# A change to a kernel

A Trainium2 kernel in raw Bass. Each change is traced through the code before it is run; then its result is given, and at the end why.

## The inputs

From the reference program:

~~~python
D_MODEL = 1024
BATCH = 1
SEQ = 512
DEPTH = 1
N_MEM = 256
D_MIX = D_MODEL
D_HYENA = D_MIX // 2
HYENA_GROUPS = 8
HYENA_ORDER = 2
D_MLSTM = D_MIX - D_HYENA
MLSTM_HEADS = 4
MLSTM_HEAD_DIM = D_MLSTM // MLSTM_HEADS
MLSTM_CHUNK = 64
FILTER_BANDS = 16
FILTER_EMB = 1 + 2 * FILTER_BANDS
FILTER_HIDDEN = 64
FILTER_DIRS = 2
FILTER_CH = HYENA_ORDER * FILTER_DIRS * D_HYENA
FILTER_OUT_SCALE = 0.05
DECAY_TARGET = 1e-2
SHORT_DECAY_PCT = 0.3
LONG_DECAY_PCT = 1.5
XATTN_HEADS = 4
XATTN_HEAD_DIM = D_MODEL // XATTN_HEADS
D_FF = 4 * D_MODEL
EPS = 1e-6
HY_COLS = (HYENA_ORDER + 1) * D_HYENA
ML_QK_COLS = 2 * D_MLSTM
ML_GATE_COLS = 4 * MLSTM_HEADS
D_IN_PROJ = HY_COLS + ML_QK_COLS + 2 * D_MLSTM + ML_GATE_COLS
DEPTH_2 = 2
CONV_WIDTH = 512
CONV_K = 3
SWA_HEADS = 8
SWA_KV_HEADS = 2
SWA_HEAD_DIM = 64
WINDOW = 128
SWA_BLOCK = 128
GLA_HEADS = 4
GLA_DK = 64
GLA_DV = 128
GLA_GATE_RANK = 16
GLA_GATE_TAU = 16.0
GLA_CHUNK = 64
MLA_HEADS = 4
MLA_Q_RANK = 256
MLA_NOPE = 64
def setup_inputs(seed=0):
    out = dict(first_inputs(seed))
    for name, value in second_inputs(seed + 1).items():
        if name != "x":
            out[name + "_2"] = value
    return out
def setup_inputs(seed=0):
    import zlib
    import numpy as np
    out = dict(_drawn_inputs(seed))
    spreads = {}
    factors = {'hy_filt_freq1': 8.0,
     'hy_filt_freq2': 8.0,
     'hy_norm_g': 4.785,
     'ml_conv_b': 5.215,
     'ml_norm_g': 4.918,
     'norm_x_g': 8.0,
     'norm_mem_g': 8.0,
     'norm_ff_g': 3.277,
     'ev_sinks_2': 8.0,
     'od_gla_b_gate_2': 7.186,
     'od_gla_norm_g_2': 8.0,
     'od_mla_q_norm_g_2': 8.0,
     'od_mla_kv_norm_g_2': 8.0}
    for name, (base, spread) in spreads.items():
        noise = np.random.default_rng([zlib.crc32(name.encode()), seed]).standard_normal(out[name].shape)
        drawn = base * np.exp(spread * noise) if base else spread * noise
        out[name] = jnp.asarray(drawn.astype(out[name].dtype))
    for name, factor in factors.items():
        out[name] = (out[name] * factor).astype(out[name].dtype)
    return out
~~~

## The kernel

This version passes the check below. Parts that the changes do not touch are left out, as marked.

~~~python
import math
from contextlib import ExitStack
import numpy as _np
import concourse.bass as bass
from concourse import mybir
P = 128
T = 512
D = 1024
KT = D // P
HALF = T // 2
HALVES = slice(0, HALF), slice(HALF, T)
N_MEM = 256
# ... lines 13 to 15 left out
PANEL_COLS = 256
PANEL = KT * PANEL_COLS
FF_GROUPS = 16
GLU_GROUPS = 11
ALPHA = 4.0 ** 0.25
# ... lines 21 to 44 left out
F16 = mybir.dt.float16
# ... lines 46 to 50 left out
        self.banks, self.done, self.free, self.n, self.at = banks, done, free, 0, {}
    def take(self, key):
        assert key not in self.at, key
        self.at[key] = self.n
# ... lines 55 to 69 left out
def build(nc, x_in, mem_in, weights, params, small_w, const, dft, y_out):
    with ExitStack() as ctx:
# ... lines 72 to 74 left out
        def sem(name):
            if name not in sems:
                sems[name] = ctx.enter_context(nc.semaphore(name))
            return sems[name]
# ... lines 79 to 83 left out
        G = Ring(psum_b + [psum_den], sem("g_done"), [sem(f"g_free{i}") for i in range(4)])
        X = sb("X", KT, T)
# ... lines 86 to 89 left out
        U16 = parts(U[:, :, :].rearrange("p a b -> p (a b)"), KT, T)
        MIX16 = parts(MIX[:, :, :].rearrange("p a b -> p (a b)"), KT, T)
        W = [sb(f"W{i}", PANEL) for i in range(2)]
        W_PARTS = sb("W_PARTS", 2, PANEL)
        W16 = W_PARTS[:, :, :].rearrange("p a b -> p (a b)").bitcast(F16).rearrange("p (s l c) -> p s l c", s=2, l=2)
# ... lines 95 to 97 left out
        RINV = sb("RINV", T)
# ... lines 99 to 103 left out
        ARENA_N = 20800
        ARENA = sb("ARENA", ARENA_N)
        def par(name, j=0, p=P):
            return PAR[0:p, PARAM[name][0] + j:PARAM[name][0] + j + 1]
# ... lines 108 to 163 left out
        QX = m.take(8, T)
# ... lines 165 to 171 left out
        GF = m.take(4, T)
        NT = Arena(8192).take(8, T)
        def panel_homes(region):
# ... lines 175 to 182 stand in the diff
        EV = m.take(12, T)
        QE16 = parts(m.take(4 * T), 4, T)
        KE16 = parts(m.take(T), 1, T)
# ... lines 186 to 205 left out
        CQ, CKV, KR = VML[:, 0:2, :], VML[:, 2:3, :], VML[:, 3:4, :]
# ... lines 207 to 211 left out
        AT = MIX[:, :, :].rearrange("p a b -> p (a b)")
# ... lines 213 to 236 left out
        def groups(b, heads, n):
# ... lines 238 to 257 left out
                self.high_steps = both + [(("high", c), tiles) for c, tiles in chunks]
# ... lines 259 to 262 left out
        NORMS = ("mix", "mem", "x", "ff", "final", "ln_mix0", "ln_ffn0", "ln_mix1", "ln_ffn1")
        NORMS_LN = NORMS[5:]
# ... lines 265 to 267 left out
        SUMMED = {"x": "out", "ff": "xo", "final": FF, "ln_mix0": "eo", "ln_ffn0": GLU0, "ln_mix1": "oo", "ln_ffn1": GLU1}
        HEAD = {"ff": ("ff", "up", 0), "final": "ea", "ln_mix0": ("glu0", "gate", 0), "ln_ffn0": "gqk", "ln_mix1": ("glu1", "gate", 0)}
        def head_panel(name, n):
            return panel_of[HEAD[name]] + n
        def sum_tile(name):
            return 1 if name in NORMS_LN else 0
        def x_tile(name, kt, half):
            source = SUMMED[name]
# ... lines 276 to 281 left out
        def _(pe):
# ... lines 283 to 288 left out
            def panel(home=None):
                g = len(released)
                if home is None:
                    home = regular[0] % 2
                    regular[0] += 1
                pe.wait_ge(sem("panel_low"), g + 1)
                home_of.append(home)
                earlier.append(last_in.get(home))
                last_in[home] = g
                released.append(None)
                return HOMES[home], g
# ... lines 300 to 335 left out
            def half_panels(names, keys, homes, rhs, wait=None, inside=None, after=None, between=None):
                ws = []
                for half in range(2):
                    for n in range(2):
# ... lines 340 to 344 left out
                        for pair in (((0, 1),) if wait and n == 0 else ((0,), (1,))):
                            banks = {m: reuse(A, keys[n](m, half)) for m in pair}
                            for kt in range(KT):
                                if wait and n == 0:
                                    wait(kt, half)
# ... lines 350 to 362 left out
            def project(name, tiles, rhs, first_wait=None, head=None, homes=None, tail=None, middle=None, first=0):
# ... lines 364 to 366 left out
                def halves(q0, **hooks):
                    half_panels([name] * 2, [lambda m, half, q=q0 + n: (name, 2 * q + m, half) for n in range(2)], rhs=rhs, **hooks)
                    tile_list[name].extend(((name, 2 * (q0 + n) + m, half), 2 * (q0 + n) + m, HALVES[half], None)
                                           for half in range(2) for n in range(2) for m in range(2))
                q = first
                if head:
                    halves(0, homes=homes, wait=low_halves(head), **second_sums(head))
                    q = 2
                while q < panels - (2 if tail else 0):
# ... lines 376 to 378 left out
                    wait = first_wait if q == 0 else None
                    for pair in (((0, 1),) if wait else ((0,), (1,))):
                        banks = {m: reuse(A, (name, 2 * q + m)) for m in pair}
                        for kt in range(KT):
                            if wait:
                                wait(kt)
# ... lines 385 to 389 left out
                        tile_list[name].extend(((name, 2 * q + m), 2 * q + m, slice(0, T), q if m else None) for m in pair)
                    released[g] = A.done, A.n
                    q += 1
# ... lines 393 to 399 stand in the diff
                    panel_of.setdefault(name, g)
                    w = w.rearrange("p l (k c) -> p l k c", k=KT)
                    for tt in range(row_tiles):
                        bank = reuse(A, (name, q, tt))
                        for kt in range(KT):
                            last = product(bank[:, 0:PANEL_COLS], lambda l: src[:, l, kt, tt * P:(tt + 1) * P],
# ... lines 406 to 415 left out
            def mean_sum(name, half):
                bank = reuse(B, ("mean", name, half))
                pe.wait_ge(sem("x_summed"), 2 * NORMS_LN.index(name) + half + 1)
                nc.tensor.matmul(bank[:, 0:HALF], ones, ROOT[:, HALVES[half]], start=True, stop=False)
                for kt in (KT - 2, KT - 1):
                    key = x_tile(name, kt, half)
                    pe.wait_ge(A.freed_sem(key), A.freed_at(key))
                    last = nc.tensor.matmul(bank[:, 0:HALF], ones, X[:, kt, HALVES[half]], start=False, stop=kt == KT - 1)
                last.then_inc(B.done, 1)
            def sums_between(name):
                def run(n):
                    if name in NORMS_LN and n == 0:
                        mean_sum(name, 0)
                    if n == sum_tile(name):
                        norm_sum(name, 0)
                return run
            def second_sums(name):
                if name in NORMS_LN:
# ... lines 434 to 440 stand in the diff
                data = ones_wide.bitcast(F16)[:, 0:T]
                for _ in range(n):
# ... lines 443 to 672 left out
            project_panel("km", 0, MEM16, N_MEM, first_wait=low_whole("mem"), home=IN_ARENA[0])
# ... lines 674 to 720 left out
            project("xo", 8, MIX16, first_wait=copied("ox"), tail="ff")
            def mlp(M):
                half_panels([(M.name,) + key for key in M.head],
                            [lambda m, half, key=key: (M.name,) + key + (m, half) for key in M.head], IN_ARENA, U16,
                            wait=low_halves(M.norm), **second_sums(M.norm))
                for key in M.later_ups:
                    w, g = panel()
# ... lines 728 to 733 left out
                        last.then_inc(A.done, 1)
                    released[g] = A.done, A.n
                kept = {}
# ... lines 737 to 743 stand in the diff
                def step_done(g, last):
                    steps_done[0] += 1
                    last.then_inc(sem(f"down_step_{M.name}"), 1)
                    released[g] = sem(f"down_step_{M.name}"), steps_done[0]
                banks = {}
                for n, (key, tiles) in enumerate(M.low_steps):
                    w, g = weights(key, tiles)
                    final = n == len(M.low_steps) - 1
                    for m in range(4):
                        if n == 0:
                            banks[m] = reuse(A, (M.name, "y", m))
                        for i, kt in enumerate(tiles):
                            if m == 0:
                                pe.wait_ge(sem(f"hidden_low_{M.name}"), kt + 1)
# ... lines 758 to 777 left out
                between = sums_between(M.next_norm)
# ... lines 779 to 845 left out
            project("eo", 8, MIX16, first_wait=lambda kt: (pe.wait_ge(sem("short_low"), kt + 1) if kt < 4 else copied("oe")(kt - 4)),
                    tail="ln_mix0")
# ... lines 848 to 886 left out
            def gla_outputs(t):
# ... lines 888 to 894 left out
                for hh in range(2):
                    h = 2 * t + hh
                    bank = reuse(A, ("go", h))
                    for b in range(4):
                        at = AT[:, at_base(hh, 2 * b):at_base(hh, 2 * b) + P * (b + 1)].rearrange("p (i c) -> p i c", i=2)
# ... lines 900 to 988 left out
            project("oo", 8, MIX16, first_wait=lambda kt: (pe.wait_ge(sem("gla_low"), kt + 1) if kt < 4 else copied("om")(kt - 4)),
                    tail="ln_mix1")
# ... lines 991 to 997 left out
        BIAS = {"ln_mix0": "mix_b0", "ln_ffn0": "ffn_b0", "ln_mix1": "mix_b1", "ln_ffn1": "ffn_b1"}
        GAIN = {"ln_mix0": "mix_g0", "ln_ffn0": "ffn_g0", "ln_mix1": "mix_g1", "ln_ffn1": "ffn_g1"}
        in_qk = lambda kt, half: QK[:, kt, HALVES[half]]
        in_qx = lambda kt, half: QX[:, kt, HALVES[half]]
        in_nt = lambda kt, half: NT[:, kt, HALVES[half]]
        in_x = lambda kt, half: X[:, kt, HALVES[half]]
        in_mem = lambda kt, half: MEM[:, kt, :]
        @block.scalar
        def _(act):
# ... lines 1007 to 1011 left out
            def squares(name, half, src, ready=None):
# ... lines 1013 to 1015 left out
                for kt in range(KT):
                    if ready:
                        ready(kt)
                    nc.scalar.activation(square_tile(kt), src(kt, half), ACT.Square).then_inc(sem("squared"), 1)
# ... lines 1020 to 1026 left out
            def split(g):
                act.wait_ge(landed[g % 2], 16 * (g // 2 + 1))
                if earlier[g] is not None:
                    act.wait_ge(*released[earlier[g]])
                nc.scalar.activation(HOMES[home_of[g]][:, 0, :], W[g % 2][:, :], ACT.Copy, scale=W_SCALE).then_inc(sem("panel_high"), 1)
            def used(name, n=0):
                split(panel_of[name] + n + 2)
            def high(ready, n, out, src, signal, bias=None):
                act.wait_ge(ready, n)
                if bias is None:
                    nc.scalar.activation(out, src, ACT.Copy).then_inc(sem(signal), 1)
                else:
                    nc.scalar.activation(out, src, ACT.Identity, bias=bias).then_inc(sem(signal), 1)
            def high_tile(name, half, kt, src, parts16):
                high(sem(f"gained_{name}"), 8 * half + kt + 1, parts16[:, 0, kt, HALVES[half]], src(kt, half), f"high_{name}")
            def norm(name, src, out, parts16, meanwhile):
# ... lines 1043 to 1050 stand in the diff
                    for kt in range(KT):
                        high_tile(name, half, kt, out, parts16)
            def copy_out(R, key, out, src, func=ACT.Copy, scale=1.0):
                when_done(act, R, key)
                nc.scalar.activation(out, src, func, scale=scale).then_inc(R.freed_sem(key), 1)
            def root_rows(name, out, n, R=B):
                key = ("ss", name)
                when_done(act, R, key)
                nc.scalar.activation(out, R.bank(key)[0:64, :], ACT.Sqrt, bias=EPS[0:64, 0:1], scale=1.0 / n).then_inc(R.freed_sem(key), 1)
# ... lines 1060 to 1110 left out
            def used_panels(M, keys):
                for key in keys:
                    split(panel_of[(M.name, key) if key in M.down_panels else (M.name,) + key] + 2)
            def mlp(M):
                if not M.gated:
                    first_tiles(M, 1, 0)
                split(head_panel(M.norm, 2))
                split(head_panel(M.norm, 3))
                for j in range(1 if M.gated else 2):
                    first_tiles(M, j, 1)
                    hidden_high(M, j)
                for j in range(1 if M.gated else 2, M.groups):
# ... lines 1123 to 1138 stand in the diff
                    for kt in range(KT):
# ... lines 1140 to 1147 stand in the diff
                            nc.scalar.activation(x, x, ACT.Identity, bias=bias).then_inc(sem(f"high_{name}"), 1)
            act.dma_start(PAR[:, :], params).then_inc(sem("params_landed"), 16)
            n_ones = CONST["ones"][1]
            act.wait_ge(sem("eps_set"), 2)
            root_table()
            squares("mix", 0, in_x, lambda kt: act.wait_ge(sem(f"x_landed0_{kt // 2}"), 16))
            root("mix", 0)
            split(0)
            for kt in range(KT):
                high_tile("mix", 0, kt, in_qk, U16)
            split(1)
# ... lines 1159 to 1172 left out
            def centre_tap(j):
                when_done(act, A, ("in", j))
                nc.scalar.activation(conv_tile(j), A.bank(("in", j))[:, :], ACT.Identity, bias=par("conv_b", j),
                                     scale=par("conv_w1", j)).then_inc(sem("centre_tap"), 1)
# ... lines 1177 to 1190 left out
            nc.scalar.activation(ROWS[0:64, 2, :], ROWS[0:64, 2, :], ACT.Ln, bias=1.0).then_inc(sem("softplus"), 1)
# ... lines 1192 to 1284 left out
            for ct in range(4):
                key = ("rn", "hy", ct)
                high(B.freed_sem(key), B.freed_at(key), MIX16[:, 0, ct, :], HY[:, ct, :], "hy_high")
# ... lines 1288 to 1308 left out
            def high_tiles(name, parts16, tiles):
                for key, j, cols, q in tiles:
                    when_done(act, A, key)
                    nc.scalar.activation(parts16(0, j)[:, cols], A.bank(key)[:, 0:cols.stop - cols.start], ACT.Copy, scale=DESCALE)\
                        .then_inc(sem(f"high_{name}"), 1)
# ... lines 1314 to 1361 left out
            def output_high(name, tiles, first):
                for j in range(tiles):
                    when_done(act, A, (name, j))
                    nc.scalar.activation(MIX16[:, 0, first + j, :], A.bank((name, j))[:, :], ACT.Copy).then_inc(sem(f"high_{name}"), 1)
            def used_all(name, panels):
# ... lines 1367 to 1373 stand in the diff
            def eq_high(q):
                high_tiles("eq", lambda l, j: QE16[:, l, j, :], [(("eq", j), j, slice(0, T), None) for j in (2 * q, 2 * q + 1)])
                used(("eq", q))
# ... lines 1377 to 1380 left out
            used_all("ea", 2)
# ... lines 1382 to 1398 left out
            row_copies(SWA, 2)
            row_copies(SWA, 3)
            for j in range(4):
# ... lines 1402 to 1408 stand in the diff
                for key, j, cols, q in tiles:
                    dest = GQ[:, j, cols] if j < 2 else GK[:, j - 2, cols]
                    copy_out(A, key, dest, A.bank(key)[:, 0:cols.stop - cols.start], scale=DESCALE * 64 ** -0.5 if j < 2 else DESCALE)
                    if q is not None:
                        used("gqk", q)
            layer_norm("ln_ffn0", lambda: gla_tiles(tile_list["gqk"][:2]))
            gla_tiles(tile_list["gqk"][2:4])
            used_all("gqk", 2)
# ... lines 1417 to 1429 left out
            for t in range(2):
                nc.scalar.activation(BC[:, t, :], BC[:, t, :], ACT.Ln, bias=1.0).then_inc(sem("gla_softplus"), 1)
# ... lines 1432 to 1453 left out
            for n in range(3):
                src, scale = (CQ[:, n, :], 1 / 16) if n < 2 else (CKV[:, 0, :], 128 ** -0.5)
                when_free(act, A, ("cq", min(n, 1)))
                nc.scalar.activation(OGL[:, 1 + n, :], src, ACT.Square, scale=scale).then_inc(sem("lat_squared"), 1)
# ... lines 1458 to 1465 left out
            nc.scalar.activation(ROOT[0:64, :], G.bank("lat_ss")[0:64, :], ACT.Sqrt, bias=EPS[0:64, 0:1]).then_inc(G.freed_sem("lat_ss"), 1)
# ... lines 1467 to 1475 left out
            for n in range(3):
                key = ("lat", n // 2)
                high(A.freed_sem(key), A.freed_at(key), LAT16[:, 0, n, :], CQN[:, n, :], "lat_high")
# ... lines 1479 to 1511 left out
            used(("gr", 1))
            row_copies(MLA, 3)
# ... lines 1514 to 1521 stand in the diff
        @block.vector
        def _(dve):
# ... lines 1524 to 1528 left out
            def inverse(name, half):
                when_free(dve, B, ("sum", name, half))
                link(nc.vector.reciprocal(RINV[:, HALVES[half]], ROOT[:, HALVES[half]]))
            def split(g):
                home = HOMES[home_of[g]]
                dve.wait_ge(sem("panel_high"), g + 1)
                nc.vector.scalar_tensor_tensor(out=home[:, 1, :], in0=W[g % 2][:, :], scalar=W_SCALE, in1=home[:, 0, :],
                                               op0=ALU.mult, op1=ALU.subtract).then_inc(sem("panel_low"), 1)
            def used(name, n=0):
                split(panel_of[name] + n + 2)
            def used_all(name, panels):
                for q in range(panels):
                    used(name, q)
# ... lines 1542 to 1559 stand in the diff
                if SUMMED[name] in (FF, GLU0, GLU1):
                    at //= 2
                for add in first:
                    add()
                for half in range(2):
                    if name in NORMS_LN:
                        centre(name, half)
# ... lines 1567 to 1579 stand in the diff
                if source in (FF, GLU0, GLU1):
                    for half in range(2):
                        for pair in range(2):
                            lists[half].append(lambda half=half, pair=pair: add_pair((source.name, "z", half, pair), 4 + 2 * pair, HALVES[half]))
                else:
# ... lines 1585 to 1595 stand in the diff
                cols = HALVES[half]
                when_done(dve, B, key)
                nc.vector.tensor_scalar(MU[:, cols], B.bank(key)[:, 0:HALF], 1.0 / D, None, ALU.mult).then_inc(B.freed_sem(key), 1)
                when_free(dve, B, key)
                for kt in range(KT):
                    nc.vector.tensor_tensor(X[:, kt, cols], X[:, kt, cols], MU[:, cols], ALU.subtract).then_inc(sem("centred"), 1)
            def output_low(name, tiles, first):
                for j in range(tiles):
                    key = (name, j)
                    dve.wait_ge(sem(f"high_{name}"), j + 1)
                    nc.vector.tensor_tensor(MIX16[:, 1, first + j, :], A.bank(key)[:, :], MIX16[:, 0, first + j, :], ALU.subtract)\
                        .then_inc(A.freed_sem(key), 1)
            def inverse_rows(name, out, src, R=B):
                when_free(dve, R, ("ss", name))
                nc.vector.reciprocal(out, src).then_inc(sem(f"{name}_inverse"), 1)
            def low_tiles(name, parts16, tiles):
                for n, (key, j, cols, q) in enumerate(tiles):
                    dve.wait_ge(sem(f"high_{name}"), n + 1)
                    nc.vector.scalar_tensor_tensor(out=parts16(1, j)[:, cols], in0=A.bank(key)[:, 0:cols.stop - cols.start], scalar=DESCALE,
                                                   in1=parts16(0, j)[:, cols], op0=ALU.mult, op1=ALU.subtract).then_inc(A.freed_sem(key), 1)
                    if q is not None:
                        used(name, q)
            def add_tile(key, kt, cols):
                when_done(dve, A, key)
                nc.vector.scalar_tensor_tensor(out=X[:, kt, cols], in0=A.bank(key)[:, 0:cols.stop - cols.start], scalar=DESCALE,
                                               in1=X[:, kt, cols], op0=ALU.mult, op1=ALU.add).then_inc(A.freed_sem(key), 1)
            def add_pair(key, kt, cols):
                when_done(dve, A, key)
                x = X[:, kt:kt + 2, cols]
                nc.vector.scalar_tensor_tensor(out=x, in0=A.bank(key)[:, :].rearrange("p (a t) -> p a t", a=2), scalar=DESCALE,
                                               in1=x, op0=ALU.mult, op1=ALU.add).then_inc(A.freed_sem(key), 1)
            def row_max(R, b):
                st = R.stat[:, b % 2]
                W_ = R.width(b)
                if b >= 2:
                    when_done(dve, R.ring, (R.name, "t", b - 2, len(R.trans(b - 2)) - 1))
                for s in range(R.banks):
                    key = (R.name, b, s)
                    when_done(dve, A, key)
                    src = A.bank(key)[:, :].rearrange("p (h w) -> p h w", w=R.stride)[:, :, 0:W_]
# ... lines 1636 to 1638 left out
                    else:
# ... lines 1640 to 1643 left out
                        else:
                            src, out = src[:, 0, :], out[:, 0, :]
# ... lines 1646 to 1671 left out
            def used_panels(M, keys):
                for key in keys:
                    split(panel_of[(M.name, key) if key in M.down_panels else (M.name,) + key] + 2)
            def mlp(M, scaled=None):
                def hidden(j, half=None):
                    cols, ext = (slice(0, T), ()) if half is None else (HALVES[half], (half,))
                    n = cols.stop - cols.start
                    for m in range(2):
# ... lines 1680 to 1687 left out
                        if j >= 2:
                            dve.wait_ge(sem(f"hidden_low_{M.name}"), 2 * (j - 2) + m + 1)
# ... lines 1690 to 1706 left out
                for j in range(1 if M.gated else 2, M.groups):
                    if M.gated:
                        used_panels(M, [("gate", j)])
                        hidden(j)
                        used_panels(M, [("up", j)])
                    else:
                        used_panels(M, [("up", j)])
                        hidden(j)
                n = len(M.low_steps) - 1
                used_panels(M, M.down_panels[:n])
                if scaled:
                    dve.wait_ge(sem("scaled"), scaled)
                for m in range(4):
# ... lines 1720 to 1726 stand in the diff
            taps = PAR[:, PARAM["conv_w0"][0]:PARAM["conv_w2"][0] + PARAM["conv_w2"][1]]
            nc.vector.tensor_scalar(taps, taps, DESCALE, None, ALU.mult).then_inc(sem("taps_scaled"), 1)
            for half in range(2):
                inverse("mix", half)
                gain_tiles("mix", half, in_x, in_qk, "norm_mix")
                if half == 0:
                    split(0)
                for kt in range(KT):
                    low("high_mix", 8 * half + kt + 1, U16[:, 1, kt, HALVES[half]], in_qk(kt, half), U16[:, 0, kt, HALVES[half]],
# ... lines 1736 to 1741 left out
            def conv(j):
# ... lines 1743 to 1747 left out
                nc.vector.scalar_tensor_tensor(out=y[:, 0:T - 1], in0=bank[:, 1:T], scalar=par("conv_w2", j), in1=y[:, 0:T - 1],
                                               op0=ALU.mult, op1=ALU.add).then_inc(A.freed_sem(("in", j)), 1)
# ... lines 1750 to 1781 left out
            nc.vector.tensor_tensor(ROWS[0:64, 2, :], ROWS[0:64, 4, :], ROWS[0:64, 5, :], ALU.add).then_inc(sem("m_rows"), 1)
# ... lines 1783 to 1892 left out
            def ml_low():
                for h in range(4):
                    key = ("rn", "ml", h)
                    dve.wait_ge(sem("ml_high"), h + 1)
                    nc.vector.scalar_tensor_tensor(out=MIX16[:, 1, 4 + h, :], in0=B.bank(key)[:, :], scalar=par("ml_norm", h),
                                                   in1=MIX16[:, 0, 4 + h, :], op0=ALU.mult, op1=ALU.subtract).then_inc(B.freed_sem(key), 1)
            def butterflies(what, o, kt):
                for part in range(2):
# ... lines 1901 to 1910 left out
                    nc.vector.tensor_tensor(plus, e, A.bank(odd)[:, :], ALU.add).then_inc(A.freed_sem(odd), 1)
            def multiply(o, kt):
                when_free(dve, A, ("spec", o, kt, 1, 1))
                for sign in range(2):
# ... lines 1915 to 1926 left out
                    nc.vector.tensor_tensor(YC[tile], PR[0], PR[1], ALU.subtract).then_inc(sem("product"), 1)
                    dve.wait_ge(sem("sine_parts"), 4 * o + n + 1)
                    nc.vector.tensor_tensor(YS[tile], PR[2], PR[3], ALU.add).then_inc(sem("product"), 1)
# ... lines 1930 to 1936 left out
            for o in range(2):
# ... lines 1938 to 1951 left out
                for ct in range(4):
# ... lines 1953 to 1957 left out
                    nc.vector.scalar_tensor_tensor(out=z, in0=z, scalar=par(f"skip{o}", ct),
                                                   in1=A.bank(key)[:, :].rearrange("p (a t) -> p a t", a=2),
                                                   op0=ALU.mult, op1=ALU.add).then_inc(A.freed_sem(key), 1)
# ... lines 1961 to 1969 left out
            first, second = arrivals("x")
            for add in first[:4]:
                add()
            split(panel_of["out"] + 4)
            inverse("mem", 0)
            gain_tiles("mem", 0, in_mem, in_mem, "norm_mem")
            for add in first[4:]:
                add()
# ... lines 1978 to 1984 stand in the diff
                for j in (2 * q, 2 * q + 1):
                    dve.wait_ge(sem("high_km"), j + 1)
                    nc.vector.scalar_tensor_tensor(out=KM16[:, 1, j, :], in0=A.bank(("km", j))[:, 0:N_MEM], scalar=DESCALE,
                                                   in1=KM16[:, 0, j, :], op0=ALU.mult, op1=ALU.subtract).then_inc(A.freed_sem(("km", j)), 1)
            def qx_low(q):
                for j in (2 * q, 2 * q + 1):
                    dve.wait_ge(sem("high_qx"), j + 1)
                    nc.vector.scalar_tensor_tensor(out=QX16[:, 1, j, :], in0=A.bank(("qx", j))[:, :], scalar=DESCALE,
                                                   in1=QX16[:, 0, j, :], op0=ALU.mult, op1=ALU.subtract).then_inc(A.freed_sem(("qx", j)), 1)
# ... lines 1994 to 2046 left out
            def eq_low(q):
                for j in (2 * q, 2 * q + 1):
                    dve.wait_ge(sem("high_eq"), j + 1)
                    nc.vector.scalar_tensor_tensor(out=QE16[:, 1, j, :], in0=A.bank(("eq", j))[:, :], scalar=DESCALE,
                                                   in1=QE16[:, 0, j, :], op0=ALU.mult, op1=ALU.subtract).then_inc(A.freed_sem(("eq", j)), 1)
# ... lines 2052 to 2080 left out
            dve.wait_ge(sem("scaled"), 16)
# ... lines 2082 to 2121 left out
            def gla_keep(idx):
# ... lines 2123 to 2126 left out
                for hh in range(2):
                    key = ("ga", idx, hh)
                    when_done(dve, G, key)
                    bank, at = G.bank(key), at_base(hh, I)
# ... lines 2131 to 2207 left out
            dve.wait_ge(sem("scaled"), 48)
# ... lines 2209 to 2212 left out
        def _(pool):
# ... lines 2214 to 2222 left out
            def norm_low(name, src, parts16, halves=None):
                for half in (range(n_pieces(name)) if halves is None else halves):
                    for kt in range(KT):
                        pool.wait_ge(sem(f"high_{name}"), 8 * half + kt + 1)
                        out, high_part = parts16[:, 1, kt, HALVES[half]], parts16[:, 0, kt, HALVES[half]]
                        nc.gpsimd.tensor_tensor(out, src(kt, half), high_part, ALU.subtract).then_inc(sem(f"low_{name}"), 1)
# ... lines 2229 to 2250 left out
                    nc.gpsimd.tensor_tensor(HY[:, ct, :], HY[:, ct, :], HY[:, 4 + 4 * o + ct, :], ALU.mult).then_inc(sem("z_gated"), 1)
            def mlp(M):
                for n in range(2 * M.groups):
# ... lines 2254 to 2264 stand in the diff
            def sum_x(name, half):
                out = ROOT[:, HALVES[half]]
                for kt in range(KT - 2):
                    when_free(pool, A, x_tile(name, kt, half))
                    if kt:
                        ins = nc.gpsimd.tensor_tensor(out, in_x(0, half) if kt == 1 else out, in_x(kt, half), ALU.add)
                        if kt < KT - 3:
                            link(ins)
                        else:
                            ins.then_inc(sem("x_summed"), 1)
            def layer_norm(name):
# ... lines 2276 to 2282 stand in the diff
            rescale("final")
            layer_norm("ln_mix0")
            mlp(GLU0)
            layer_norm("ln_ffn0")
            pool.wait_ge(sem("scaled"), 48)
# ... lines 2288 to 2301 left out
        def _(sp):
            def load(g, i=None):
# ... lines 2304 to 2307 left out
                src = weights[g] if i is None else weights[i * 2 + g]
                sp.dma_start(W[g % 2][:, :], src).then_inc(landed[g % 2], 16)
            for n in range(4):
                sp.dma_start(X[:, 2 * n:2 * n + 2, HALVES[0]], x_in[:, 2 * n:2 * n + 2, HALVES[0]]).then_inc(sem(f"x_landed0_{n}"), 16)
            sp.wait_ge(sem("x_landed0_1"), 16)
            load(0)
            sp.dma_start(X[:, :, HALVES[1]], x_in[:, :, HALVES[1]]).then_inc(sem("x_landed1"), 16)
# ... lines 2315 to 2324 left out
            for half, k0, k1 in stores:
                sp.wait_ge(sem("y_ready"), 8 * half + k1)
                sp.dma_start(y_out[:, k0:k1, HALVES[half]], U[:, k0:k1, HALVES[half]]).then_inc(sem("y_stored"), 16)
# ... lines 2328 to 2341 left out
def _down_panels(w):
    n = w.shape[0] // 512
    low, high = [[w[512 * c:512 * c + 512, h:h + 512].reshape(4, P, 512).transpose(1, 0, 2).reshape(P, PANEL) for c in range(n)] for h in (0, 512)]
# ... lines 2345 to 2393 left out
    for name, key, layer in (("norm_mix", "norm_mix_g", 0), ("norm_x", "norm_x_g", 0), ("norm_mem", "norm_mem_g", 0),
                             ("norm_ff", "norm_ff_g", 0), ("hy_norm", "hy_norm_g", 0), ("ml_norm", "ml_norm_g", 0),
                             ("mix_g0", "ln_mix_g_2", 0), ("mix_g1", "ln_mix_g_2", 1), ("mix_b0", "ln_mix_b_2", 0),
                             ("mix_b1", "ln_mix_b_2", 1), ("ffn_g0", "ln_ffn_g_2", 0), ("ffn_g1", "ln_ffn_g_2", 1),
                             ("ffn_b0", "ln_ffn_b_2", 0), ("ffn_b1", "ln_ffn_b_2", 1), ("gla_b", "od_gla_b_gate_2", 0),
                             ("gla_norm", "od_gla_norm_g_2", 0), ("q_norm", "od_mla_q_norm_g_2", 0),
# ... lines 2400 to 2414 left out
    for name, key in (("filt_b1", "hy_filt_b1"), ("filt_f1", "hy_filt_freq1"),
                      ("filt_b2", "hy_filt_b2"), ("filt_f2", "hy_filt_freq2")):
# ... lines 2417 to 2490 left out
~~~

## The check

Each version is built for the chip and then run in the instruction-level simulator with its race detector on. The run must end, and the outputs must be finite and agree with the reference within bounds. A version can fail by a data race, a semaphore race, a deadlock, NaN or inf, wrong values, a read of memory that it has not written, or a refusal by the build. The simulator fills memory that was never written with NaN and refuses most reads of bytes that still belong to an earlier tile.

## Change 1, to the kernel above

~~~diff
--- before.py
+++ after.py
@@ -175,8 +175,9 @@
             return region.bitcast(F16).rearrange("p (s l c) -> p s l c", s=2, l=2)
         spare16 = panel_homes(ARENA[:, 12288:16384])
         mix16w = panel_homes(MIX[:, :, :].rearrange("p a b -> p (a b)"))
-        HOMES = [W16[:, 0], W16[:, 1], spare16[:, 0], spare16[:, 1], mix16w[:, 0], mix16w[:, 1]]
-        IN_ARENA, IN_MIX = (2, 3), (4, 5)
+        last16 = ARENA[:, ARENA_N - PANEL:].bitcast(F16).rearrange("p (l c) -> p l c", l=2)
+        HOMES = [W16[:, 0], W16[:, 1], spare16[:, 0], spare16[:, 1], mix16w[:, 0], mix16w[:, 1], last16]
+        IN_ARENA, IN_MIX, IN_LAST = (2, 3), (4, 5), 6
         SQ_REST = Arena(16384).take(4, HALF)
         square_tile = lambda kt: SQ[:, kt, :] if kt < 4 else SQ_REST[:, kt - 4, :]
         m = Arena()
@@ -393,7 +394,7 @@
                 if middle:
                     middle()
                 if tail:
-                    halves(q, homes=None, between=sums_between(tail))
+                    halves(q, homes=(None, IN_LAST) if tail in HEAD else None, between=sums_between(tail))
             def project_rows(name, panels, src, row_tiles):
                 for q in range(panels):
                     w, g = panel()
@@ -434,7 +435,12 @@
                     return dict(inside=lambda: mean_sum(name, 1), after=lambda n: norm_sum(name, 1) if n == 0 else None)
                 return dict(inside=lambda: norm_sum(name, 1))
             def low_halves(name):
-                return lambda kt, half: pe.wait_ge(sem(f"low_{name}"), 8 * half + kt + 1)
+                def wait(kt, half):
+                    if name not in NORMS_LN:
+                        pe.wait_ge(sem(f"low_{name}"), 8 * half + kt + 1)
+                    else:
+                        pe.wait_ge(sem(f"low_{name}" if kt % 2 else f"even_low_{name}"), 4 * half + kt // 2 + 1)
+                return wait
             def low_whole(name):
                 return lambda kt: pe.wait_ge(sem(f"low_{name}"), 8 * (n_pieces(name) - 1) + kt + 1)
             def keep_busy(n):
@@ -737,7 +743,7 @@
                 steps_done = [0]
                 def weights(key, tiles):
                     if key not in kept:
-                        w, g = panel()
+                        w, g = panel(IN_LAST if key == M.down_panels[-1] else None)
                         panel_of[M.name, key] = g
                         kept[key] = w.rearrange("p l (k c) -> p l k c", k=len(tiles)), g
                     return kept[key]
@@ -1043,8 +1049,6 @@
                 root_table()
                 for half in range(2):
                     squares(name, half, src, lambda kt: when_free(act, A, x_tile(name, kt, half)))
-                    if half == 0:
-                        split(head_panel(name, 1))
                     root(name, half)
                     if half:
                         meanwhile()
@@ -1123,16 +1127,17 @@
                     first_tiles(M, j)
                     used_panels(M, [(what, j) for what in M.ups])
                     hidden_high(M, j)
-                used_panels(M, M.down_panels[:-2])
+                used_panels(M, M.down_panels[:-3])
+                act.wait_ge(sem(f"hidden_low_{M.name}"), 2 * M.groups)
+                used_panels(M, M.down_panels[-3:-2])
                 if M.next_norm in HEAD:
-                    split(head_panel(M.next_norm, 0))
+                    for n in range(2):
+                        split(head_panel(M.next_norm, n))
             def layer_norm(name, meanwhile=None):
                 n = NORMS_LN.index(name)
                 root_table()
                 for half in range(2):
                     squares(name, half, in_x, lambda kt: act.wait_ge(sem("centred"), 16 * n + 8 * half + kt + 1))
-                    if half == 0 and name in HEAD:
-                        split(head_panel(name, 1))
                     root(name, half, eps=1)
                     if half and meanwhile:
                         meanwhile()
@@ -1140,8 +1145,8 @@
                         x, bias = in_x(kt, half), par(BIAS[name], kt)
                         if name == "ln_ffn1":
                             high(sem(f"gained_{name}"), 8 * half + kt + 1, U[:, kt, HALVES[half]], x, "y_ready", bias)
-                        elif kt % 2:
-                            high(sem(f"biased_{name}"), 4 * half + kt // 2 + 1, U16[:, 0, kt, HALVES[half]], x, f"high_{name}")
+                        elif kt % 2 == 0:
+                            high(sem(f"gained_{name}"), 8 * half + kt + 1, U16[:, 0, kt, HALVES[half]], x, f"high_{name}", bias)
                         else:
                             act.wait_ge(sem(f"gained_{name}"), 8 * half + kt + 1)
                             nc.scalar.activation(U16[:, 0, kt, HALVES[half]], x, ACT.Identity, bias=bias)
@@ -1367,7 +1372,8 @@
                 for q in range(panels):
                     used(name, q)
             used_all("xo", 2)
-            split(head_panel("ff", 0))
+            for n in range(2):
+                split(head_panel("ff", n))
             norm("ff", in_x, in_nt, U16, lambda: first_tiles(FF, 0, 0))
             mlp(FF)
             norm("final", in_x, in_x, U16, lambda: copy_tiles("ea", lambda j: EV[:, EA[j], :], tile_list["ea"][:2]))
@@ -1402,7 +1408,8 @@
                 high(sem("short_mixed"), j + 1, MIX16[:, 0, j, :], EV[:, 8 + j, :], "short_high")
             output_high("oe", 4, 4)
             used_all("eo", 2)
-            split(head_panel("ln_mix0", 0))
+            for n in range(2):
+                split(head_panel("ln_mix0", n))
             layer_norm("ln_mix0", lambda: first_tiles(GLU0, 0, 0))
             mlp(GLU0)
             def gla_tiles(tiles):
@@ -1514,8 +1521,11 @@
             for h in range(4):
                 high(sem("gla_mixed"), h + 1, MIX16[:, 0, h, :], OGL[:, h, :], "gla_high")
             output_high("om", 4, 4)
-            used_all("oo", 2)
-            split(head_panel("ln_mix1", 0))
+            used("oo", 0)
+            act.wait_ge(sem("gla_low"), 4)
+            used("oo", 1)
+            for n in range(2):
+                split(head_panel("ln_mix1", n))
             layer_norm("ln_mix1", lambda: first_tiles(GLU1, 0, 0))
             mlp(GLU1)
             layer_norm("ln_ffn1")
@@ -1542,18 +1552,19 @@
             def low(ready, n, out, src, high_part, signal):
                 dve.wait_ge(sem(ready), n)
                 nc.vector.tensor_tensor(out, src, high_part, ALU.subtract).then_inc(sem(signal), 1)
-            def gain_tiles(name, half, src, out, gain, midway=None):
+            def gain_tiles(name, half, src, out, gain, late={}):
                 here = name in BIAS and name != "ln_ffn1"
-                for kt in (*range(KT), KT):
-                    if kt < KT:
-                        nc.vector.scalar_tensor_tensor(out=out(kt, half), in0=src(kt, half), scalar=par(gain, kt), in1=RINV[:, HALVES[half]],
-                                                       op0=ALU.mult, op1=ALU.mult).then_inc(sem(f"gained_{name}"), 1)
-                    if here and kt and kt % 2 == 0:
+                for kt in range(KT):
+                    nc.vector.scalar_tensor_tensor(out=out(kt, half), in0=src(kt, half), scalar=par(gain, kt), in1=RINV[:, HALVES[half]],
+                                                   op0=ALU.mult, op1=ALU.mult).then_inc(sem(f"gained_{name}"), 1)
+                    if here and kt % 2:
                         x = out(kt - 1, half)
-                        dve.wait_ge(sem(f"gained_{name}"), 8 * half + kt)
-                        nc.vector.tensor_scalar(x, x, par(BIAS[name], kt - 1), None, ALU.add).then_inc(sem(f"biased_{name}"), 1)
-                    if midway and kt == 1:
-                        midway()
+                        dve.wait_ge(sem(f"high_{name}"), 8 * half + kt)
+                        nc.vector.scalar_tensor_tensor(out=U16[:, 1, kt - 1, HALVES[half]], in0=x, scalar=par(BIAS[name], kt - 1),
+                                                       in1=U16[:, 0, kt - 1, HALVES[half]], op0=ALU.add, op1=ALU.subtract)\
+                            .then_inc(sem(f"even_low_{name}"), 1)
+                    if kt in late:
+                        late[kt]()
             def norm(name, src, out, gain):
                 first, second = arrivals(name)
                 at = sum_tile(name) + 1
@@ -1567,13 +1578,9 @@
                     if half == 0:
                         for add in second[:at]:
                             add()
-                        if name in HEAD:
-                            split(head_panel(name, 1))
                     inverse(name, half)
-                    gain_tiles(name, half, src, out, gain, second[at] if half == 0 and at + 1 < len(second) else None)
-                    if half == 0:
-                        for add in second[at + 1 if at + 1 < len(second) else at:]:
-                            add()
+                    late = dict(zip((1, 5) if len(second) - at > 1 else (6 if name == "ln_ffn1" else 4,), second[at:])) if half == 0 else {}
+                    gain_tiles(name, half, src, out, gain, late)
             def arrivals(name):
                 lists = [], []
                 source = SUMMED[name]
@@ -1585,11 +1592,14 @@
                     for key, kt, cols, q in tile_list[source]:
                         def add(key=key, kt=kt, cols=cols, q=q):
                             add_tile(key, kt, cols)
-                            if q is not None:
+                            if q is not None and source == "out":
                                 used(source, q)
+                            elif q == 0:
+                                used_all(source, 2)
                         lists[cols.start > 0].append(add)
                     if source != "out":
                         lists[0].insert(4, lambda: split(head_panel(name, 0)))
+                        lists[0].insert(7, lambda: split(head_panel(name, 1)))
                 return lists
             def centre(name, half):
                 key = ("mean", name, half)
@@ -1720,7 +1730,8 @@
                     add_tile((M.name, "y", m), m, slice(0, T))
                 used_panels(M, M.down_panels[n:-2])
                 if M.next_norm in HEAD:
-                    split(head_panel(M.next_norm, 0))
+                    for n in range(2):
+                        split(head_panel(M.next_norm, n))
             def layer_norm(name):
                 norm(name, in_x, in_x, GAIN[name])
             dve.wait_ge(sem("params_landed"), 16)
@@ -1978,7 +1989,7 @@
             second[0]()
             split(panel_of["out"] + 5)
             inverse("x", 0)
-            gain_tiles("x", 0, in_x, in_qx, "norm_x", second[1])
+            gain_tiles("x", 0, in_x, in_qx, "norm_x", {1: second[1]})
             second[2]()
             second[3]()
             def km_low(q):
@@ -2254,11 +2265,26 @@
                     pool.wait_ge(sem(f"hidden_high_{M.name}"), n + 1)
                     nc.gpsimd.tensor_tensor(G16[:, 1, n, :], GF[:, n % 4, :], G16[:, 0, n, :], ALU.subtract)\
                         .then_inc(sem(f"hidden_low_{M.name}"), 1)
+            def odd_low(name):
+                for half in range(2):
+                    for kt in range(1, KT, 2):
+                        pool.wait_ge(sem(f"high_{name}"), 8 * half + kt + 1)
+                        nc.gpsimd.tensor_tensor(U16[:, 1, kt, HALVES[half]], in_x(kt, half), U16[:, 0, kt, HALVES[half]], ALU.subtract)\
+                            .then_inc(sem(f"low_{name}"), 1)
             def rescale(name):
                 for n in range(2 * KT):
-                    x = in_x(n % KT, n // KT)
-                    pool.wait_ge(sem(f"low_{name}"), n + 1)
-                    nc.gpsimd.tensor_scalar(x, x, ALPHA, None, ALU.mult).then_inc(sem("scaled"), 1)
+                    kt, half = n % KT, n // KT
+                    x = in_x(kt, half)
+                    if name not in NORMS_LN:
+                        pool.wait_ge(sem(f"low_{name}"), n + 1)
+                    elif kt % 2:
+                        pool.wait_ge(sem(f"low_{name}"), n // 2 + 1)
+                    else:
+                        pool.wait_ge(sem(f"even_low_{name}"), n // 2 + 1)
+                    if name in NORMS_LN and kt % 2 == 0:
+                        nc.gpsimd.tensor_scalar(x, x, par(BIAS[name], kt), ALPHA, ALU.add, ALU.mult).then_inc(sem("scaled"), 1)
+                    else:
+                        nc.gpsimd.tensor_scalar(x, x, ALPHA, None, ALU.mult).then_inc(sem("scaled"), 1)
             norm_low("mem", in_mem, MEM16)
             norm_low("x", in_qx, U16)
             norm_low("ff", in_nt, U16)
@@ -2276,7 +2302,7 @@
                 sum_x(name, 0)
                 sum_x(name, 1)
                 if name != "ln_ffn1":
-                    norm_low(name, in_x, U16)
+                    odd_low(name)
                     rescale(name)
             mlp(FF)
             norm_low("final", in_x, U16)
~~~

### Trace

1. The diff, in order:
- HOMES gains `last16`, which is ARENA[18752:20800]; IN_LAST = 6.
- Tail panels take `(None, IN_LAST)` if the tail is in HEAD.
- `low_halves` splits its wait for the ln names between `low_` (odd kt) and `even_low_` (even kt).
- The last down panel goes to IN_LAST.
- ACT moves the split of head panel 1 ahead of the norms and adds waits on `hidden_low` and `gla_low`.
- ACT's even/odd treatment of ln tiles changes.
- DVE `gain_tiles` computes the even low parts and takes a `late` dict. `norm` builds that dict from `second[at:]`.
- `arrivals` splits both source panels after tile 1 and inserts head 1 at index 7. DVE `mlp` splits both heads.
- The call for "x" passes `{1: second[1]}`.
- Pool gets `odd_low` and a new `rescale`.

2. Space of `last16`. PANEL = 8*256 = 2048 floats, so it starts at 20800-2048 = 18752. spare16 ends at 16384 and SQ_REST ends at 16384+4*256 = 17408, so neither overlaps. Does attention data still live there when xo+3 is split? ACT runs `used_all("xo", 2)`. Its first split, xo+2, uses the home of xo+0 if the regular homes alternate, and waits for that release through `act.wait_ge(*released[earlier[g]])`. PE's xo+0 waits for the copied ox tiles. The mixing inputs are therefore finished first. For oo, `gla_low` >= 4 is also awaited. Other tenants of the region are in left-out lines.

3. Down panel. `used_panels(M, M.down_panels[-3:-2])` splits down[-3]+2 = down[-1], which lives in home 6. Does the new wait `hidden_low` >= 2*groups (32 for FF, 22 for GLU) block for ever? Pool increments it after `hidden_high` n+1, and ACT's loop has issued `hidden_high(M, j)` for the last j before the wait. No cycle is visible there.

4. Order of splits on ACT and DVE around xo. ACT: xo+2, xo+3, head 0, head 1. On DVE, the first list is t0, t1 (then `used_all`: xo+2, xo+3), t2, t3, S0, t4, t5, S1, t6, t7, because `insert(4)` and then `insert(7)` are applied. The order of g agrees. The MLP head homes are IN_ARENA, so these two splits do not need the tail panels to be released.

5. The ln even tiles. At kt = 1, half 0, DVE waits `high_` >= 1, which is ACT's tile 0. At kt = 7, half 0, it waits for 7, which covers tile 6. At kt = 7, half 1, it waits for 15, tile 6 of half 1. The low part is (x + bias) - high, and ACT's high part is Identity with the same bias. PE waits `even_low` >= 4*half + kt//2 + 1: 1 for (0,0) and 8 for (6,1). DVE makes four increments per half, eight in all, so this closes.

6. The ln odd tiles. ACT writes the high part, then x in place with the bias, and increments after the second. Pool's `odd_low` waits 8*half+kt+1: 2 first, 16 last. PE waits `low_` at 1 to 8, against eight increments.

7. Rescale. n = 0 waits even_low 1, n = 2 waits 2, n = 8 waits 5 and n = 15 waits low 8. An even tile still lacks its bias in x, and `par(BIAS[name], kt), ALPHA, ALU.add, ALU.mult` gives (x+b)*ALPHA. `even_low` follows ACT's read, because DVE waited on `high_`, and it fires when DVE's own read completes. All operands are SBUF, legal for GpSimd.

8. The `late` dict. The question is whether every entry of `second[at:]` receives a key. The line is `zip((1, 5) if len(second) - at > 1 else (6 if name == "ln_ffn1" else 4,), second[at:])`. `zip` stops at the shorter sequence, so at most two entries are kept.
- ln_mix0 and ln_mix1 (sources eo, oo): `sum_tile` = 1, so at = 2. The second list has four tiles, two remain, and the keys are 1 and 5. Complete.
- final (source FF): at = 1 // 2 = 0. Two pairs, keys 1 and 5. Complete.
- ln_ffn0 and ln_ffn1: at = 2 // 2 = 1. One pair remains, key 4 or 6. Complete.
- ff (source xo): "ff" is not in `NORMS_LN = NORMS[5:]`, so `sum_tile` = 0 and at = 1, and "xo" is not FF or a GLU.

9. Length of `second` for ff. `project("xo", 8, ..., tail="ff")` has four panels of two tiles. Whole panels 0 and 1 give tiles 0 to 3 with cols.start = 0. The tail `halves(q)` extends `tile_list` for two halves, n in 0..1 and m in 0..1. Half 1 therefore gives tiles 4, 5, 6 and 7 with cols.start = 256. `lists[cols.start > 0].append(add)` puts exactly these four into `second`, and the inserts touch only `lists[0]`. The "x" path names four entries too, `second[0]` to `second[3]`.

10. Trip through norm("ff"). Half 0: `second[:1]` adds tile 4. `second[1:]` holds tiles 5, 6 and 7, and the dict is {1: tile 5, 5: tile 6}. Tile 7 of half 1 has no key. The removed loop `for add in second[at + 1 if at + 1 < len(second) else at:]` used to run tiles 6 and 7, and nothing replaces it. At half 1 `late` is {}. So `add_tile(("xo", 7, 1), ...)` is never issued.

11. Consequence. That instruction's `.then_inc(A.freed_sem(key), 1)` is missing. ACT's `norm("ff", ...)` runs `squares(name, half, src, lambda kt: when_free(act, A, x_tile(name, kt, half)))`. At kt = 7, half 1 it waits for the free count of that bank, which stays one short. Could a later tile in the same bank supply the increment? PE must pass `reuse(A, ...)` for that bank, which needs the same missing release. ACT stays stuck before the half 1 root, and DVE's inverse of half 1 then has no root. PE, Pool and SP starve behind them. The body of `x_tile` for this case is left out, but a bank that is never freed also stops the ring on its next turn.

12. Could wrong values appear first? X[:, 7, 256:512] would lack the xo contribution, but no output is stored before the ff norm finishes, and it cannot finish. No race found in steps 2 to 7 is met earlier.

13. Weighing. The even/odd handshake, the rescale and the split order all close. The certain fault, on every schedule, is the third late addition dropped by `zip` in norm("ff"). It leaves a PSUM bank of ring A unreleased and a wait on it that can never be met. The forecast is a deadlock in the norm before the first MLP.

Verdict before the run: it deadlocks (chance of passing: 4 in 100).

### Result

The version deadlocked.

~~~text
DeadlockException: Deadlock detected!
simulate(): machine quiescent with 76 timeline(s) still parked — deadlock:
  core 0 I-13209: parked on SemWait { wait: SyncWait { sync_type: semaphore, id: 103, ant_name: Some("a_free2"), wait_mode: sem_ge_imm, wait_value: Some(44), wait_reg: None }, receive_overhead_ns: 8 }
  core 0 I-15605: parked on SemWait { wait: SyncWait { sync_type: semaphore, id: 106, ant_name: Some("b_free0"), wait_mode: sem_ge_imm, wait_value: Some(19), wait_reg: None }, receive_overhead_ns: 7 }
[cut]
~~~

## Trying a fix

Steps 10 and 11 found it. I-13209's a_free2 >= 44 is likely ACT's wait for the unadded ff tile 7; I-15605's b_free0 >= 19 is likely DVE's inverse behind the missing root. Neither engine is named, and the message is cut.

~~~diff
--- before.py
+++ after.py
@@ -1582,4 +1582,7 @@
                     late = dict(zip((1, 5) if len(second) - at > 1 else (6 if name == "ln_ffn1" else 4,), second[at:])) if half == 0 else {}
                     gain_tiles(name, half, src, out, gain, late)
+                    if half == 0:
+                        for add in second[at + 2:]:
+                            add()
             def arrivals(name):
                 lists = [], []
~~~

For ff, at is 1, so the new slice holds exactly tile 7 of half 1, added before DVE turns to half 1. Every other norm leaves at most two entries and gets an empty slice, so nothing is added twice. The added tile needs only PE's xo products, not the later norm. The risk is a second fault after this point that the deadlock hid: tenants of last16 in left-out lines, or the new even and odd handshakes. Chance of passing: 85 in 100.

The patched version passed the check.

The run confirms that issuing the add of tile 7, half 1 removes the deadlock, and that no hidden second fault fails the check; the patched version was not run on a chip. The patch cures the fault. Tile 7 is added after all the half 0 gains, as before the change, and the two earlier positions stay. A third key in the `zip` for "ff" would also serve. Matching the message to engines was a guess at left-out lines.

## Why change 1 failed

The rule that decides the case comes from the code: a wait for a count can be met only if every increment it counts is issued. Before the change, the loop `for add in second[at + 1 if at + 1 < len(second) else at:]` ran whatever the midway call had not, for a list of any length.

A chip would hang too (not run): the increment is absent from the program, and the debugging page of the Trainium skill lists unsatisfiable semaphore waits as a cause of hangs.

The trace in hindsight. The cause was reached correctly. Step 10 decided it, resting on the count in step 9. Step 11 predicted two waits that fit the two printed lines, one for an A bank never freed and one for a half 1 `inverse` without its root; it relied on the left-out body of `x_tile`. Step 2 left other tenants of the `last16` region open. The patched version keeps that region, and its pass covers them in the simulator only.

To carry over. When a "run the rest" loop is replaced by a `zip` of fixed positions with a list, count the list for every caller; each dropped entry also drops the semaphore increment it carried.
